# A change to a kernel

A Trainium2 kernel in raw Bass. Each change is traced through the code before it is run; then its result is given, and at the end why.

## The inputs

From the reference program:

~~~python
D_MODEL = 2048
BATCH = 1
SEQ = 256
DEPTH = 2
N_A_LAYERS = DEPTH // 2
N_B_LAYERS = DEPTH - N_A_LAYERS
MLA_HEADS = 16
Q_LORA = 512
KV_LORA = 512
QK_NOPE = 128
QK_ROPE = 64
QK_HEAD = QK_NOPE + QK_ROPE
V_HEAD = 128
MLA_WIDTH = MLA_HEADS * V_HEAD
A_IN_COLS = Q_LORA + KV_LORA + QK_ROPE + MLA_WIDTH
ROPE_THETA = 10000.0
Q_BLOCK = 128
DIL_GROUPS = ((128, 1), (512, 4), (2048, 16))
N_GROUPS = 3
DIL_HEADS = 16
DIL_HEAD_DIM = 128
DIL_WIDTH = DIL_HEADS * DIL_HEAD_DIM
B_Q_COLS = N_GROUPS * DIL_WIDTH
B_IN_COLS = B_Q_COLS + DIL_WIDTH
KV_SHARED_COLS = 2 * N_GROUPS * DIL_WIDTH
LOOKBACK = 128
BAND_BLK = 128
ALIBI_MAX = 8.0
EPS = 1e-6
NEG_INF = -1e30
kernel_name = "yoco_mla_dilated_alibi_hybrid"
_drawn_inputs = setup_inputs
def setup_inputs(seed: int = 0) -> dict:
    key = jax.random.key(seed)
    ks = jax.random.split(key, 20)
    f32 = jnp.float32
    def w(k, shape, fan_in):
        return jax.random.normal(k, shape, f32) * (fan_in ** -0.5)
    def gain(k, shape):
        return 1.0 + 0.02 * jax.random.normal(k, shape, f32)
    nA, nB = N_A_LAYERS, N_B_LAYERS
    return {
        "x": jax.random.normal(ks[0], (BATCH, SEQ, D_MODEL), f32),
        "a_ln": gain(ks[1], (nA, D_MODEL)),
        "a_w_in": w(ks[2], (nA, D_MODEL, A_IN_COLS), D_MODEL),
        "a_ln_q": gain(ks[3], (nA, Q_LORA)),
        "a_w_q_up": w(ks[4], (nA, Q_LORA, MLA_HEADS * QK_HEAD), Q_LORA),
        "a_ln_kv": gain(ks[5], (nA, KV_LORA)),
        "a_w_kv_up": w(ks[6], (nA, KV_LORA, MLA_HEADS * (QK_NOPE + V_HEAD)), KV_LORA),
        "a_q_norm": gain(ks[7], (nA, QK_HEAD)),
        "a_k_norm": gain(ks[8], (nA, QK_HEAD)),
        "a_w_o": w(ks[9], (nA, MLA_WIDTH, D_MODEL), MLA_WIDTH),
        "kv_ln": gain(ks[10], (D_MODEL,)),
        "kv_w": w(ks[11], (D_MODEL, KV_SHARED_COLS), D_MODEL),
        "kv_k_norm": gain(ks[12], (N_GROUPS, DIL_HEAD_DIM)),
        "b_ln": gain(ks[13], (nB, D_MODEL)),
        "b_w_in": w(ks[14], (nB, D_MODEL, B_IN_COLS), D_MODEL),
        "b_q_norm": gain(ks[15], (nB, N_GROUPS, DIL_HEAD_DIM)),
        "b_w_o": w(ks[16], (nB, DIL_WIDTH, D_MODEL), DIL_WIDTH),
    }
def setup_inputs(seed=0):
    import zlib
    import numpy as np
    out = dict(_drawn_inputs(seed))
    spreads = {}
    factors = {'a_ln': 8.0,
     'a_ln_q': 8.0,
     'a_ln_kv': 8.0,
     'a_q_norm': 8.0,
     'a_k_norm': 8.0,
     'kv_ln': 8.0,
     'kv_k_norm': 8.0,
     'b_ln': 8.0,
     'b_q_norm': 8.0}
    for name, (base, spread) in spreads.items():
        noise = np.random.default_rng([zlib.crc32(name.encode()), seed]).standard_normal(out[name].shape)
        drawn = base * np.exp(spread * noise) if base else spread * noise
        out[name] = __import__('jax').numpy.asarray(drawn.astype(out[name].dtype))
    for name, factor in factors.items():
        out[name] = (out[name] * factor).astype(out[name].dtype)
    return out
~~~

## The kernel

This version passes the check below. Parts that the changes do not touch are left out, as marked.

~~~python
from contextlib import ExitStack
import numpy as np
import concourse.bass as bass
from concourse import mybir
F32 = mybir.dt.float32
F32R = mybir.dt.float32r
ALU = mybir.AluOpType
ACT = mybir.ActivationFunctionType
AX_X = mybir.AxisListType.X
P = 128
HP = P // 2
SEQ = 256
D = 2048
KC = D // P
TILES = SEQ // P
HEADS = 16
PAIRS = HEADS // 2
LORA = 512
LC = LORA // P
ROPE = 64
# ... lines 21 to 27 left out
STEP = 2 * 512
SET_UPS = 2 + 2
MLA_STEPS = 8
Q_STEP = 2 * 384
# ... lines 32 to 39 stand in the diff
B_QUARTERS = B_STEPS // 2
MLA_FILL_0 = 3
OUT_A_FILL_0 = MLA_FILL_0 + 3 * PAIRS
B_FILL_0 = OUT_A_FILL_0 + 4
# ... lines 44 to 47 left out
Q01, K01, K2V0, V12, Q2GATE = range(5)
B_CHAINS = [(Q01, 3, 4), (K01, 7, 4), (K2V0, 11, 2), (Q2GATE, 19, 2)]
MLA_CHAIN_0 = 2
B_CHAIN_0 = MLA_CHAIN_0 + 2 * PAIRS
# ... lines 52 to 54 left out
UNITS = 4
# ... lines 56 to 63 left out
def mla_units(i, s, later):
    return [(i - back, back % 2, stage, s + 8 * (back - 1) - 3 - stage)
            for back in (2, 1) if back <= later
            for stage in (3, 2, 1, 0) if 0 <= s + 8 * (back - 1) - 3 - stage < UNITS]
def b_round(i, k):
# ... lines 69 to 74 stand in the diff
GAIN_COLS = {}
_at = 0
for _n, _w in (("a_ln", KC), ("kv_ln", KC), ("b_ln", KC), ("ln_q", LC), ("ln_kv", LC), ("q_nope", 1), ("k_nope", 1),
# ... lines 78 to 87 left out
    _at += _w
N_MLA_CONSTS = CONST_COLS["sin"][1]
# ... lines 90 to 96 stand in the diff
            return ctx.enter_context(nc.sbuf_tensor(name, shape, dt))
        def sem(name):
            return ctx.enter_context(nc.semaphore(name))
# ... lines 100 to 104 left out
        xa = split_pair("xa", [P, KC, SEQ])
# ... lines 106 to 111 left out
        k_per = sb("k_per", [P, TILES, ROPE])
        pe_sq = sb("pe_sq", [P, TILES, ROPE])
        pe_ss = sb("pe_ss", [P, TILES])
# ... lines 115 to 117 left out
        gate = sb("gate", [P, 2, TILES, 2 * P])
# ... lines 119 to 135 left out
        r_half = sb("r_half", [P, TILES])
# ... lines 137 to 140 left out
        acc = ctx.enter_context(nc.psum_tensor("acc", [P, 2, TILES, 512], F32))
        score = ctx.enter_context(nc.psum_tensor("score", [P, 512], F32))
        turn = ctx.enter_context(nc.psum_tensor("turn", [P, 512], F32))
        pv_bank = ctx.enter_context(nc.psum_tensor("pv_bank", [P, 512], F32))
# ... lines 145 to 160 left out
        k_pe = cst("k_pe").rearrange("p (t d) -> p t d", t=TILES)
# ... lines 162 to 200 left out
        slot_used = sem("slot_used")
# ... lines 202 to 217 left out
        rows_ready = sem("rows_ready")
        turn_full = sem("turn_full")
        turn_read = sem("turn_read")
        rot_step = sem("rot_step")
        pe_T_ready = sem("pe_T_ready")
        pe_turned = sem("pe_turned")
        pe_ready = sem("pe_ready")
        pe_sums = sem("pe_sums")
        pe_rotated = sem("pe_rotated")
        pe_squares = sem("pe_squares")
        v_act = sem("v_act")
        v_dve = sem("v_dve")
        tables = sem("tables")
        gate_tanh = sem("gate_tanh")
        gate_step = sem("gate_step")
        gate_done = sem("gate_done")
# ... lines 234 to 238 left out
        pv_ready = sem("pv_ready")
        og_ready = sem("og_ready")
# ... lines 241 to 253 left out
        def _(sp):
            def load_x(m):
                sp.dma_start(x_two(m), xT[:, 2 * m:2 * m + 2]).then_inc(x_loaded[m], 16)
            def load(n, static_n, src, width):
                s = static_n % RING
                if static_n >= RING:
                    sp.wait_ge(lo_ready, step_count(n, static_n) - (RING - 1))
                sp.dma_start(raw[:, s, 0:width], src).then_inc(raw_full[s], 16)
            load_x(0)
            sp.dma_start(gain[:], gains).then_inc(gains_loaded, 16)
            load_x(1)
            for n in range(1, 2 * 8):
# ... lines 266 to 268 left out
                if n == 7:
                    sp.dma_start(ident[:], identity).then_inc(loaded, 16)
                    sp.dma_start(phase[:, 0:N_MLA_CONSTS], consts).then_inc(loaded, 16)
# ... lines 272 to 287 stand in the diff
            with sp.Fori(0, PAIRS) as i:
                for s in range(B_STEPS):
                    load((i, B_STEPS), B_0 + s, w_b[i, s], STEP)
# ... lines 291 to 293 left out
            for j in range(OUT_FILLS):
                for t, signal in enumerate((h_half, h_ready)):
                    sp.wait_ge(signal, OUT_FILLS + j + 1)
                    sp.dma_start(out_tok[:, t, 512 * j:512 * j + 512], h[:, t, 512 * j:512 * j + 512]).then_inc(stored, 16)
            sp.wait_ge(stored, 32 * OUT_FILLS)
        @block.gpsimd
        def _(pool):
# ... lines 301 to 340 left out
        def _(act):
            def highs(n, static_n, width=STEP, count=2):
                for k in range(count):
                    m = n + k if isinstance(n, int) else n
                    sn = static_n + k
                    s = sn % RING
                    if sn >= RING:
                        act.wait_ge(slot_used, step_count(m, sn) - (RING - 1))
                    if isinstance(m, int):
                        act.wait_ge(raw_full[s], 16 * (m // RING + 1))
                    else:
                        act.wait_ge(raw_full[s], m[0] * (16 * m[1] // RING) + 16 * (sn // RING + 1))
                    nc.scalar.activation(w[0][:, s, 0:width], raw[:, s, 0:width], ACT.Copy).then_inc(hi_ready, 1)
# ... lines 354 to 357 left out
            def stream_squares(j):
                act.wait_ge(h_ready, j + 1)
                for t in range(TILES):
                    last = nc.scalar.activation(rows[:, j % 2, t], h[:, t, 512 * j:512 * j + 512], ACT.Square,
                                                accum_out=h_ss[:, t, j:j + 1])
                last.then_inc(x_squares, 1)
            def stream_highs(dst, ln, m):
                act.wait_ge(h_turned, m + 1)
                for c in range(2):
                    last = nc.scalar.activation(dst[0][:, 2 * m + c], h_turned_to(m)[:, c], ACT.Copy,
                                                scale=gn(ln)[:, 2 * m + c:2 * m + c + 1])
# ... lines 369 to 372 left out
            def chain_squares(c, buf, steps, pair, width):
                act.wait_ge(slot_used, steps)
                nc.scalar.activation(rows[:, buf, :, 0:width], acc[:, pair, :, 0:width], ACT.Square)\
                    .then_inc(squares, 1)
# ... lines 377 to 383 left out
            def latent_highs(c, k):
                ln = gn("ln_kv" if c == 0 else "ln_q")
                act.wait_ge(turn_full, 2 * c + k + 1)
                for m in range(2):
                    last = nc.scalar.activation(lat[0][:, c, 2 * k + m], latent_bank(c, k)[:, m * SEQ:(m + 1) * SEQ],
                                                ACT.Copy, scale=ln[:, 2 * k + m:2 * k + m + 1])
                last.then_inc(lat_hi, 1)
# ... lines 391 to 402 left out
            act.dma_start(raw[:, 0, 0:STEP // 2], w_in[0, :, 0:STEP // 2]).then_inc(first_full, 16)
            act.dma_start(raw[:, 0, STEP // 2:STEP], w_in[0, :, STEP // 2:STEP]).then_inc(raw_full[0], 16)
# ... lines 405 to 410 left out
            nc.scalar.activation(half[:], half[:], ACT.Copy).then_inc(tables_loaded, 1)
            act.wait_ge(gains_loaded, 16)
            act.wait_ge(x_loaded[0], 16)
            nc.scalar.activation(xa[0][:, 0], x_chunk(0), ACT.Copy, scale=gn("a_ln")[:, 0:1]).then_inc(first_x_hi, 1)
            act.wait_ge(first_full, 16)
            nc.scalar.activation(w[0][:, 0, 0:STEP // 2], raw[:, 0, 0:STEP // 2], ACT.Copy).then_inc(first_hi, 1)
            nc.scalar.activation(xa[0][:, 1], x_chunk(1), ACT.Copy, scale=gn("a_ln")[:, 1:2]).then_inc(x_split, 1)
            act.wait_ge(raw_full[0], 16)
            nc.scalar.activation(w[0][:, 0, STEP // 2:STEP], raw[:, 0, STEP // 2:STEP], ACT.Copy).then_inc(hi_ready, 1)
            act.wait_ge(x_loaded[1], 16)
            nc.scalar.activation(xa[0][:, 2], x_chunk(2), ACT.Copy, scale=gn("a_ln")[:, 2:3]).then_inc(first_x_hi, 1)
            act.wait_ge(raw_full[1], 16)
            nc.scalar.activation(w[0][:, 1, 0:STEP // 2], raw[:, 1, 0:STEP // 2], ACT.Copy).then_inc(first_hi, 1)
            nc.scalar.activation(xa[0][:, 3], x_chunk(3), ACT.Copy, scale=gn("a_ln")[:, 3:4]).then_inc(x_split, 1)
            nc.scalar.activation(w[0][:, 1, STEP // 2:STEP], raw[:, 1, STEP // 2:STEP], ACT.Copy).then_inc(hi_ready, 1)
# ... lines 426 to 432 stand in the diff
                    token_squares(n - 7)
                if n == 11:
                    chain_squares(0, 0, 8, 0, LORA)
                if n == 12:
                    half_r(0)
                if n in (13, 14):
                    latent_highs(0, n - 13)
                if n == 15:
                    chain_squares(1, 1, 16, 1, LORA)
# ... lines 442 to 467 stand in the diff
            def mla_keys_turned(par, rnd):
                base = par * 768
# ... lines 470 to 481 left out
            def mla_attend(i, s, later):
                for pair, _, stage, u in mla_units(i, s, later):
                    if stage == 3:
                        unit_store(pair * UNITS + u, pair, u)
                    if stage == 1:
# ... lines 487 to 516 stand in the diff
                if k in H_SQUARES_AT:
                    stream_squares(H_SQUARES_AT.index(k))
# ... lines 519 to 524 left out
            def b_attend(i, s):
                if s == 1:
                    turned(b_round(i, 0), qT[:, 1024:1536], 512, q_gain[:, 2:3])
                for stage, u in b_units(s):
                    U = (i - 1) * UNITS + (B_UNIT_0 + u)
                    if stage == 3:
                        band_store((i - 1) * UNITS + u, i - 1, u)
                    if stage == 1:
                        if u:
                            act.wait_ge(out_made, (i - 1) * UNITS + u)
# ... lines 535 to 585 left out
            def turned_swapped(rnd, g):
                act.wait_ge(turn_full, rnd + 1)
                dst, src = (x.rearrange("p (a h k) -> p a h k", h=2, k=HP) for x in (kT[:, g * 512:(g + 1) * 512], turn[:]))
                for half in range(2):
                    last = nc.scalar.activation(dst[:, :, 1 - half], src[:, :, half], ACT.Copy,
                                                scale=gn("k_group")[:, g:g + 1])
# ... lines 592 to 609 left out
        def _(dve):
            def lows(n, static_n, width=STEP):
                s = static_n % RING
                dve.wait_ge(hi_ready, step_count(n, static_n) + 1)
                nc.vector.tensor_tensor(w[1][:, s, 0:width], raw[:, s, 0:width], w[0][:, s, 0:width].bitcast(F32),
                                        ALU.subtract).then_inc(lo_ready, 1)
# ... lines 616 to 624 left out
            def latent_lows(c, k):
                ln = gn("ln_kv" if c == 0 else "ln_q")
                dve.wait_ge(lat_hi, 2 * c + k + 1)
                for m in range(2):
                    last = nc.vector.scalar_tensor_tensor(
                        out=lat[1][:, c, 2 * k + m], in0=latent_bank(c, k)[:, m * SEQ:(m + 1) * SEQ],
                        scalar=ln[:, 2 * k + m:2 * k + m + 1], in1=lat[0][:, c, 2 * k + m].bitcast(F32),
                        op0=ALU.mult, op1=ALU.subtract)
                last.then_inc(turn_read, 1)
# ... lines 634 to 682 left out
            def band_mask(U, B, u, bias, iteration):
# ... lines 684 to 687 left out
                for rows_at, first in ((slice(0, HP), P), (slice(HP, P), 0)):
                    last = nc.vector.tensor_tensor_reduce(
                        out=prob[rows_at, u % 2, 0:BAND], in0=score[rows_at, first:first + BAND], in1=bias[rows_at],
                        scale=1.0, scalar=-3e38, op0=ALU.add, op1=ALU.max, accum_out=top[rows_at, u:u + 1])
# ... lines 692 to 695 left out
            def band_gate(U, u, g, gates_so_far):
                if u == 0:
                    dve.wait_ge(gate_done, gates_so_far)
                dve.wait_ge(den_ready, U + 1)
                nc.vector.tensor_scalar(og[:, u % 2], g, den_inv[:, u:u + 1], None, ALU.mult).then_inc(og_ready, 1)
# ... lines 701 to 711 left out
            def unit_out(U, u, g, gates_so_far):
                if u == 0:
                    dve.wait_ge(gate_done, gates_so_far)
                dve.wait_ge(den_ready, U + 1)
                if u >= 2:
                    dve.wait_ge(og_turned, U - 1)
                dve.wait_ge(pv_ready, U + 1)
                nc.vector.scalar_tensor_tensor(out=og[:, u % 2], in0=pv, scalar=den_inv[:, u:u + 1], in1=g,
                                               op0=ALU.mult, op1=ALU.mult).then_inc(og_ready, 1)
            def gates(k, dst, pair, col=0):
                dve.wait_ge(gate_tanh, k + 1)
                nc.vector.scalar_tensor_tensor(out=dst, in0=dst, scalar=1.0, in1=acc[:, pair, :, col:col + 256],
                                               op0=ALU.add, op1=ALU.mult).then_inc(gate_step, 1)
                dve.wait_ge(gate_step, k + 1)
                for t in range(TILES):
                    last = nc.vector.tensor_scalar(dst[:, t], dst[:, t], r_half[:, t:t + 1], None, ALU.mult)
                last.then_inc(gate_done, 1)
# ... lines 729 to 760 left out
            for m2, name in enumerate(("q_rope", "k_rope")):
# ... lines 762 to 767 left out
                last.then_inc(tables, 1)
            def rotate(which, src, dst, units, step):
                def table(m):
                    return ropes[:, which, m].rearrange("p (t u d) -> p t u d", t=TILES, u=1).broadcast_to([P, TILES, units, HALF])
                lo, hi = src[:, :, :, 0:HALF], src[:, :, :, HALF:ROPE]
                a, b = rot_a[:, :, 0:units], rot_b[:, :, 0:units]
                nc.vector.tensor_tensor(a[:, :, :, 0:HALF], lo, table(0), ALU.mult)
                nc.vector.tensor_tensor(b[:, :, :, 0:HALF], hi, table(3), ALU.mult)
                nc.vector.tensor_tensor(a[:, :, :, HALF:ROPE], hi, table(2), ALU.mult)
                nc.vector.tensor_tensor(b[:, :, :, HALF:ROPE], lo, table(1), ALU.mult).then_inc(rot_step, 1)
                dve.wait_ge(rot_step, step + 1)
                nc.vector.tensor_tensor(dst[:, :, :, 0:HALF], a[:, :, :, 0:HALF], b[:, :, :, 0:HALF], ALU.subtract)
                return nc.vector.tensor_tensor(dst[:, :, :, HALF:ROPE], a[:, :, :, HALF:ROPE], b[:, :, :, HALF:ROPE],
                                               ALU.add)
            def latent_rows(c):
# ... lines 783 to 789 stand in the diff
                if n == 12:
                    latent_rows(0)
                if n in (13, 14):
                    latent_lows(0, n - 13)
                if n == 15:
# ... lines 795 to 809 stand in the diff
                nc.vector.tensor_reduce(ss[:, 0, 0:4].rearrange("p (t u) -> p t u", t=TILES),
                                        rows[:, MLA_CHAIN_0 % 2, :, 0:256].rearrange("p t (u d) -> p t u d", u=2),
                                        AX_X, ALU.add).then_inc(sums, 1)
                dve.wait_ge(sums, c + 1)
                nc.vector.tensor_tensor(ss[:, 1, 0:4].rearrange("p (t u) -> p t u", t=TILES),
                                        ss[:, 0, 0:4].rearrange("p (t u) -> p t u", t=TILES),
                                        pe_ss[:].rearrange("p (t u) -> p t u", u=1).broadcast_to([P, TILES, 2]),
                                        ALU.add).then_inc(pe_sums, 1)
# ... lines 818 to 820 left out
            def mla_query_sums(i):
                c, buf = i * 2 + (MLA_CHAIN_0 + 1), (MLA_CHAIN_0 + 1) % 2
                dve.wait_ge(squares, c + 1)
                nc.vector.tensor_reduce(ss[:, 0, 0:4].rearrange("p (t u) -> p t u", t=TILES),
                                        rows[:, buf, :, 0:2 * QK].rearrange("p t (u d) -> p t u d", u=2),
                                        AX_X, ALU.add).then_inc(sums, 1)
                dve.wait_ge(sums, c + 1)
# ... lines 828 to 834 stand in the diff
                                        k_per[:].rearrange("p t (u d) -> p t u d", u=1)
# ... lines 836 to 842 stand in the diff
                dve.wait_ge(rot_step, i * 2 + 2)
                rope = rows[:, buf, :, 0:2 * QK].rearrange("p t (u d) -> p t u d", u=2)[:, :, :, P:QK]
                rotate(0, rope, rows[:, buf, :, 2 * QK:2 * QK + P].rearrange("p t (u d) -> p t u d", u=2), 2, i * 2 + 2)\
                    .then_inc(rows_ready, 1)
# ... lines 847 to 887 stand in the diff
                for t in range(TILES):
                    if h_0 and j == OUT_FILLS - 1 and not t:
                        dve.wait_ge(first_tile, 1)
                    else:
                        dve.wait_ge(slot_used, step_0 + OUT_FILL_END[j] + 1)
                    at = h[:, t, 512 * j:512 * j + 512]
# ... lines 894 to 900 stand in the diff
                    mla_query_rotate(PAIRS - 1)
                if k in OUT_FILL_END:
# ... lines 903 to 906 left out
                lows(OUT_A_0 + 4 + k, OUT_A_0 + 4 + k)
            def b_gates(i, s):
                for stage, u in b_units(s):
# ... lines 910 to 916 stand in the diff
                for stage, u in b_units(s):
                    U = (i - 1) * UNITS + (B_UNIT_0 + u)
# ... lines 919 to 922 left out
                    if stage == 0:
                        band_mask(U, (i - 1) * UNITS + u, u, alibi[:, u // 2, u % 2], i - 1)
            def b_rows(i, par, k):
                f, _, units = B_CHAINS[k]
# ... lines 927 to 933 stand in the diff
                for s in range(B_QUARTERS):
                    if attend:
# ... lines 936 to 949 left out
                    if s == 15:
                        dve.wait_ge(slot_used, i * B_STEPS + (B_0 + 32))
                        pair = (B_FILL_0 + par + V12) % 2
                        for dst, src, cols in band_values(pair, 1):
# ... lines 954 to 960 stand in the diff
            with dve.Fori(0, (PAIRS - 2) // 2) as t:
                b_pair(t * 2 + 2, 0, True)
# ... lines 963 to 973 left out
        def _(pe):
            def use_step(n, static_n):
                pe.wait_ge(lo_ready, step_count(n, static_n) + 1)
# ... lines 977 to 981 left out
            def project(n, static_n, count, pair, x, chunk_0, chunks, width, start, stop):
                for m in range(count):
                    slot = use_step(n + m if isinstance(n, int) else n, static_n + m)
                    for k in range(chunks):
                        first, final = m == 0 and k == 0, m == count - 1 and k == chunks - 1
                        for t in range(TILES):
                            last = three(acc[:, pair, t, 0:width],
                                         lambda a: x[a][:, chunk_0 + m * chunks + k, t * P:(t + 1) * P],
                                         lambda b: w[b][:, slot, k * width:(k + 1) * width],
                                         start and first, stop and final)
                    last.then_inc(slot_used, 1)
# ... lines 993 to 1038 left out
            for n in range(2):
# ... lines 1040 to 1054 left out
                last.then_inc(slot_used, 1)
# ... lines 1056 to 1065 left out
            slot = use_step(n, n)
            pe.wait_ge(rows_ready, 1)
            for c in range(KC):
# ... lines 1069 to 1074 stand in the diff
            for t in range(TILES):
# ... lines 1076 to 1081 stand in the diff
                for h in range(2):
                    for t in range(TILES):
                        nc.tensor.transpose(turn[:, h * SEQ + t * P:h * SEQ + (t + 1) * P],
# ... lines 1085 to 1089 left out
            def mla_score(U, par, u):
# ... lines 1091 to 1095 left out
                at = h * SEQ + t * P
# ... lines 1097 to 1104 left out
            def mla_attend(i, par, s, later):
                for pair, back, stage, u in mla_units(i, s, later):
                    rnd = mla_prob_round(i if back else i - 1, u)
                    U = pair * UNITS + u
                    if stage == 3:
                        unit_turn_out(U, u)
                    if stage == 2:
                        unit_pv(U, u, rnd, mla_values((par + back) % 2, u))
                    if stage == 1:
                        unit_turn(U, u, rnd, mla_keys_of(u))
                    if stage == 0:
                        if u == 0:
                            pe.wait_ge(turn_read, mla_round(i, 1))
# ... lines 1118 to 1144 stand in the diff
                    if s == 3:
                        mla_turn(i * 2 + MLA_CHAIN_0, MLA_CHAIN_0 % 2, mla_round(i, 1) if later else 4, og_bank, P, 2 * P)
# ... lines 1147 to 1155 stand in the diff
                    if q == 0:
                        if j >= 2:
# ... lines 1158 to 1169 left out
                        if final and (k, t) == (1, 0):
                            last.then_inc(first_tile, 1)
                    last.then_inc(slot_used, 1)
                    attend(at)
# ... lines 1174 to 1183 stand in the diff
                if u:
                    pe.wait_ge(mask_done, U)
# ... lines 1186 to 1210 left out
            def b_turn(i, k, rnd, blocks):
                pe.wait_ge(rows_ready, i * 4 + (B_CHAIN_0 + k + 1))
                buf = (B_CHAIN_0 + k) % 2
                turn_rows(rnd, [(rows[:, buf, t, (blocks + h) * P:(blocks + h + 1) * P], h * SEQ + t * P)
                                for h in range(2) for t in range(TILES)])
            def b_attend(i, s):
                if s == 1:
                    b_turn(i - 1, 3, b_round(i, 0), 0)
                for stage, u in b_units(s):
                    U = (i - 1) * UNITS + (B_UNIT_0 + u)
# ... lines 1221 to 1228 left out
            def accumulator_read(i, f, later_pair):
                rows = i * 4 + B_CHAIN_0
                if f == Q01 and later_pair:
                    pe.wait_ge(v_act, i * 2 + PAIRS)
# ... lines 1233 to 1239 stand in the diff
                    pe.wait_ge(rows_ready, rows + 1)
                elif f == V12:
                    pe.wait_ge(rows_ready, rows + 2)
                else:
                    pe.wait_ge(rows_ready, rows + 3)
# ... lines 1245 to 1272 left out
            def b_last(at):
                if at in B_LAST_SLOTS:
# ... lines 1275 to 1281 stand in the diff
    return w.reshape(k // (chunks * P), chunks, P, n).transpose(0, 2, 1, 3).reshape(k // (chunks * P), P, chunks * n)
def constants():
# ... lines 1284 to 1288 left out
    at = tok.reshape(TILES, P)
# ... lines 1290 to 1303 left out
def kernel(**inputs):
# ... lines 1305 to 1307 left out
    xT = a["x"][0].T.reshape(KC, P, SEQ).transpose(1, 0, 2)
    w_a = a["a_w_in"][0]
    lat, pe_cols, gate_cols = w_a[:, 0:2 * LORA], w_a[:, 2 * LORA:2 * LORA + ROPE], w_a[:, 2 * LORA + ROPE:]
    w_in = np.concatenate([slots(lat[:, LORA:], 2), slots(lat[:, 0:LORA], 2)])
# ... lines 1312 to 1318 stand in the diff
        fills = [slots(w[:, 512 * j:512 * j + 512], 2) for j in range(OUT_FILLS)]
        return np.stack([fills[j][q] for j, q in OUT_ORDER]).reshape(OUT_STEPS // 8, 8, P, STEP)
# ... lines 1321 to 1332 left out
    w_b = np.stack(pairs)
    def col(x, n):
        return x.reshape(n, P).T
    gains = np.concatenate([
        col(a["a_ln"][0], KC), col(a["kv_ln"], KC), col(a["b_ln"][0], KC), col(a["a_ln_q"][0], LC),
        col(a["a_ln_kv"][0], LC), col(a["a_q_norm"][0][0:P], 1), col(a["a_k_norm"][0][0:P], 1),
        col(a["kv_k_norm"], GROUPS), col(a["b_q_norm"][0], GROUPS),
        np.broadcast_to(a["a_q_norm"][0][P:], (P, ROPE)), np.broadcast_to(a["a_k_norm"][0][P:], (P, ROPE))], axis=1)
# ... lines 1341 to 1347 stand in the diff
    args = [nc.dram_tensor(k, x.shape, mybir.dt.from_np(x.dtype), kind="ExternalInput").ap()
            for k, x in arrays.items()]
    args.append(nc.dram_tensor("out_tok", (P, TILES, D), F32, kind="ExternalOutput").ap())
# ... lines 1351 to 1355 left out
~~~

## The check

Each version is built for the chip and then run in the instruction-level simulator with its race detector on. The run must end, and the outputs must be finite and agree with the reference within bounds. A version can fail by a data race, a semaphore race, a deadlock, NaN or inf, wrong values, a read of memory that it has not written, or a refusal by the build. The simulator fills memory that was never written with NaN and refuses most reads of bytes that still belong to an earlier tile. The race detector takes semaphore waits and drains, with what follows from them, as order. Queue order serves between TensorE's matmuls and transposes, except in the row-tile case below; on another engine it does not order a compute instruction's write after an earlier compute instruction's read, whatever the distance. It also counts as data races, when nothing orders them, two engines on one PSUM bank and 32-partition quadrant, reads included; two matmuls from different row tiles of one tiling mode into one bank and quadrant; and two Pool instructions in which different Q7 cores both read or both write the same 16 partitions, the cores being counted from each operand's start partition. A wait on an engine's compute instruction covers its earlier compute instructions. Most reads of SBUF or PSUM bytes last written under another tensor's name are refused, padding included.

## Change 1, to the kernel above

~~~diff
--- before.py
+++ after.py
@@ -32,8 +32,12 @@
 B_STEPS = 40
 OUT_STEPS = 32
 IN_STEPS = 2 * 8 + 1
-MLA_0 = IN_STEPS
-OUT_A_0 = MLA_0 + MLA_STEPS * PAIRS
+FIRST_GATES = 2
+MLA_0 = IN_STEPS + FIRST_GATES
+LAST_STEPS = MLA_STEPS - FIRST_GATES
+OUT_A_0 = MLA_0 + MLA_STEPS * (PAIRS - 1) + LAST_STEPS
+GATE_FILLS = PAIRS // 2
+KEYS_QUERIES, GATES = range(2)
 B_0 = OUT_A_0 + OUT_STEPS
 OUT_B_0 = B_0 + B_STEPS * PAIRS
 LAST = OUT_B_0 + OUT_STEPS
@@ -69,6 +73,8 @@
     return i * 10 + (B_ROUND_0 - 5) + k
 def b_units(s):
     return [(stage, s - 2 - stage) for stage in (3, 2, 1, 0) if 0 <= s - 2 - stage < UNITS]
+def after_pairs(k):
+    return (PAIRS - 1, 1, LAST_STEPS + k) if k < FIRST_GATES else (PAIRS, 0, k - FIRST_GATES)
 B_LAST_SLOTS = [0, 1, 3, 5, 7, 9, 11, 12, 13]
 def token_order():
     return np.arange(SEQ).reshape(HP, 2, TILES).transpose(2, 1, 0).reshape(-1)
@@ -90,7 +96,7 @@
 BAND = SEQ + P
 N_PHASE = 2 * TILES * BAND
 assert _at <= N_PHASE
-def build_program(nc, xT, x_later, x_tok, identity, consts, alibis, gains, w_in, w_pe, w_kv, w_gate, w_q, w_out_a, w_b, w_out_b, out_tok):
+def build_program(nc, xT, x_later, x_tok, identity, consts, alibis, gains, w_in, w_pe, w_kv, w_gate_first, w_gate, w_q, w_out_a, w_b, w_out_b, out_tok):
     ctx = ExitStack()
     with ctx:
         def sb(name, shape, dt=F32):
@@ -272,16 +278,22 @@
                 if 7 <= n < 7 + 2 * TILES:
                     sp.dma_start(tok_parts[n - 7], x_tok[n - 7]).then_inc(tok_loaded[n - 7], 16)
             load(16, 16, w_pe, KC * ROPE)
+            for n in range(IN_STEPS, MLA_0):
+                load(n, n, w_gate_first[n - IN_STEPS], STEP)
             for m in range(2 * TILES):
                 sp.wait_ge(tok_squares, m + 1)
                 sp.dma_start(tok_parts[m], x_later[m]).then_inc(res_loaded, 16)
-            with sp.Fori(0, PAIRS) as i:
-                for k in range(2):
-                    load((i, MLA_STEPS), MLA_0 + k, w_kv[i, k], STEP)
-                for k in range(4):
-                    load((i, MLA_STEPS), MLA_0 + 2 + k, w_gate[i, k], STEP)
-                for k in range(2):
-                    load((i, MLA_STEPS), MLA_0 + 6 + k, w_q[i, k], Q_STEP)
+            def mla_pair(i, steps):
+                for s in range(steps):
+                    if s < 2:
+                        load((i, MLA_STEPS), MLA_0 + s, w_kv[i, s], STEP)
+                    elif s in (4, 5):
+                        load((i, MLA_STEPS), MLA_0 + s, w_q[i, s - 4], Q_STEP)
+                    else:
+                        load((i, MLA_STEPS), MLA_0 + s, w_gate[i, s - 2 if s < 4 else s - 4], STEP)
+            with sp.Fori(0, PAIRS - 1) as i:
+                mla_pair(i, MLA_STEPS)
+            mla_pair(PAIRS - 1, LAST_STEPS)
             with sp.Fori(0, OUT_STEPS // 8) as j:
                 for q in range(8):
                     load((j, 8), OUT_A_0 + q, w_out_a[j, q], STEP)
@@ -426,7 +438,7 @@
             for n in range(2, 4):
                 x_highs(n)
                 highs(n, n, count=1)
-            for n in range(IN_STEPS):
+            for n in range(MLA_0):
                 if n + 4 < 8:
                     x_highs(n + 4)
                 if 7 <= n < 7 + 2 * TILES:
@@ -442,26 +454,33 @@
                 if n == 16:
                     act.wait_ge(slot_used, IN_STEPS)
                     nc.scalar.activation(pe_T, acc[0:ROPE, 0, 0, 0:SEQ], ACT.Copy).then_inc(pe_T_ready, 1)
+                if n == MLA_0 - 1:
+                    latent_highs(1, 0)
+                    latent_highs(1, 1)
+                    act.wait_ge(pe_turned, 1)
+                    for t in range(TILES):
+                        last = nc.scalar.activation(k_pe[:, t], score[:, t * ROPE:(t + 1) * ROPE], ACT.Copy,
+                                                    scale=r[:, t:t + 1])
+                    last.then_inc(pe_ready, 1)
+                    for t in range(TILES):
+                        last = nc.scalar.activation(pe_sq[:, t], score[:, t * ROPE:(t + 1) * ROPE], ACT.Square,
+                                                    scale=r[:, t:t + 1], accum_out=pe_ss[:, t:t + 1])
+                    last.then_inc(pe_squares, 1)
                 highs(n + 4, n + 4, KC * ROPE if n + 4 == 16 else STEP, count=1)
-            latent_highs(1, 0)
-            latent_highs(1, 1)
-            act.wait_ge(pe_turned, 1)
-            for t in range(TILES):
-                last = nc.scalar.activation(k_pe[:, t], score[:, t * ROPE:(t + 1) * ROPE], ACT.Copy,
-                                            scale=r[:, t:t + 1])
-            last.then_inc(pe_ready, 1)
-            for t in range(TILES):
-                last = nc.scalar.activation(pe_sq[:, t], score[:, t * ROPE:(t + 1) * ROPE], ACT.Square,
-                                            scale=r[:, t:t + 1], accum_out=pe_ss[:, t:t + 1])
-            last.then_inc(pe_squares, 1)
             def gate_tanhs(steps, par, pair, col=0):
                 act.wait_ge(slot_used, steps)
                 for t in range(TILES):
                     last = nc.scalar.activation(gate[:, par, t], acc[:, pair, t, col:col + 2 * P], ACT.Tanh,
                                                 scale=r_half[:, t:t + 1])
                 last.then_inc(gate_tanh, 1)
+            def mla_gate_tanhs(i):
+                act.wait_ge(slot_used, i * MLA_STEPS + (MLA_0 + 4))
+                for t in range(TILES):
+                    last = nc.scalar.activation(gate[:, :, t], acc[:, GATES, t].rearrange("p (r d) -> p r d", r=2),
+                                                ACT.Tanh, scale=r_half[:, t:t + 1])
+                last.then_inc(gate_tanh, 1)
             def mla_keys(i, par):
-                pair = (par + MLA_FILL_0) % 2
+                pair = KEYS_QUERIES
                 chain_squares(i * 2 + MLA_CHAIN_0, MLA_CHAIN_0 % 2, i * MLA_STEPS + (MLA_0 + 2), pair, 2 * P)
                 nc.scalar.activation(v[:, par * 512:par * 512 + 512].rearrange("p (t d) -> p t d", t=TILES),
                                      acc[:, pair, :, 2 * P:4 * P], ACT.Copy).then_inc(v_act, 1)
@@ -487,30 +506,33 @@
                         unit_turned(mla_prob_round(i, u), u, mla_keys_of(u))
                     if stage == 0:
                         unit_exp(pair * UNITS + u, u, mla_keys_of(u))
-            def mla_pair(i, par, later):
-                for s in range(MLA_STEPS):
+            def mla_pair(i, par, later, steps=MLA_STEPS):
+                for s in range(steps):
                     if s == 1:
                         mla_keys(i, par)
-                    if s == 7:
-                        chain_squares(i * 2 + (MLA_CHAIN_0 + 1), (MLA_CHAIN_0 + 1) % 2, i * MLA_STEPS + (MLA_0 + 8),
-                                      (par + MLA_FILL_0 + 2) % 2, 384)
+                    if s == 5:
+                        chain_squares(i * 2 + (MLA_CHAIN_0 + 1), (MLA_CHAIN_0 + 1) % 2, i * MLA_STEPS + (MLA_0 + 6),
+                                      KEYS_QUERIES, 384)
                     if s == 2 and later:
                         mla_queries_turned(1 - par, mla_round(i, 0))
                     if s == 3:
                         mla_keys_turned(par, mla_round(i, 1) if later else 4)
                     mla_attend(i, s, later)
-                    if s == 5:
-                        gate_tanhs(i * MLA_STEPS + (MLA_0 + 6), par, (par + MLA_FILL_0 + 1) % 2)
-                    highs((i, MLA_STEPS), MLA_0 + 4 + s, Q_STEP if s in (2, 3) else STEP, count=1)
+                    if s == 3 and par:
+                        mla_gate_tanhs(i)
+                    highs((i, MLA_STEPS), MLA_0 + 4 + s, Q_STEP if s < 2 else STEP, count=1)
             mla_pair(0, 0, 0)
             mla_pair(1, 1, 1)
-            with act.Fori(0, (PAIRS - 2) // 2) as t:
+            with act.Fori(0, (PAIRS - 4) // 2) as t:
                 mla_pair(t * 2 + 2, 0, 2)
                 mla_pair(t * 2 + 3, 1, 2)
+            mla_pair(PAIRS - 2, 0, 2)
+            mla_pair(PAIRS - 1, 1, 2, LAST_STEPS)
             for k in range(OUT_STEPS):
                 if k == 2:
                     mla_queries_turned(1, mla_round(PAIRS, 0))
-                mla_attend(PAIRS, k, 2)
+                i, _, s = after_pairs(k)
+                mla_attend(i, s, 2)
                 if k == 10:
                     act.wait_ge(mask_done, UNITS * PAIRS)
                     act.dma_start(phase[:], alibis).then_inc(loaded, 16)
@@ -783,7 +805,7 @@
                 dve.wait_ge(rms_ready, c + 1)
                 nc.vector.tensor_tensor(rows[:, c], acc[:, c], rms[:, 0:TILES].rearrange("p (t d) -> p t d", d=1)
                                         .broadcast_to([P, TILES, LORA]), ALU.mult).then_inc(rows_ready, 1)
-            for n in range(9, IN_STEPS):
+            for n in range(9, MLA_0):
                 if n == 11:
                     token_mean()
                     chain_sums(0, 0, 1, LORA, 0)
@@ -795,15 +817,16 @@
                     chain_sums(1, 1, 1, LORA, 0)
                 if n == 16:
                     latent_rows(1)
+                if n == MLA_0 - 1:
+                    latent_lows(1, 0)
+                    latent_lows(1, 1)
+                    dve.wait_ge(pe_ready, 1)
+                    dve.wait_ge(tables, 5)
+                    pe4 = k_pe.rearrange("p t (u d) -> p t u d", u=1)
+                    rotate(1, pe4, k_per[:].rearrange("p t (u d) -> p t u d", u=1), 1, 0).then_inc(pe_rotated, 1)
+                    dve.wait_ge(pe_rotated, 1)
+                    dve.wait_ge(pe_squares, 1)
                 lows(n + 4, n + 4, KC * ROPE if n + 4 == 16 else STEP)
-            latent_lows(1, 0)
-            latent_lows(1, 1)
-            dve.wait_ge(pe_ready, 1)
-            dve.wait_ge(tables, 5)
-            pe4 = k_pe.rearrange("p t (u d) -> p t u d", u=1)
-            rotate(1, pe4, k_per[:].rearrange("p t (u d) -> p t u d", u=1), 1, 0).then_inc(pe_rotated, 1)
-            dve.wait_ge(pe_rotated, 1)
-            dve.wait_ge(pe_squares, 1)
             def mla_key_sums(i):
                 c = i * 2 + MLA_CHAIN_0
                 dve.wait_ge(squares, c + 1)
@@ -828,7 +851,7 @@
                 nc.vector.tensor_scalar(ms[:, 0:4], ss[:, 0, 0:4], 1.0 / QK, EPS, ALU.mult, ALU.add)\
                     .then_inc(means, 1)
             def mla_key_rows(i, par):
-                c, pair, buf = i * 2 + MLA_CHAIN_0, (par + MLA_FILL_0) % 2, MLA_CHAIN_0 % 2
+                c, pair, buf = i * 2 + MLA_CHAIN_0, KEYS_QUERIES, MLA_CHAIN_0 % 2
                 dve.wait_ge(v_act, i + 1)
                 chain_rows(c, buf, pair, 2, P)
                 nc.vector.tensor_tensor(rows[:, buf, :, 256:384].rearrange("p t (u d) -> p t u d", u=2),
@@ -836,7 +859,7 @@
                                         .broadcast_to([P, TILES, 2, ROPE]),
                                         rms_of(2, ROPE), ALU.mult).then_inc(rows_ready, 1)
             def mla_query_rows(i, par):
-                c, pair, buf = i * 2 + (MLA_CHAIN_0 + 1), (par + MLA_FILL_0 + 2) % 2, (MLA_CHAIN_0 + 1) % 2
+                c, pair, buf = i * 2 + (MLA_CHAIN_0 + 1), KEYS_QUERIES, (MLA_CHAIN_0 + 1) % 2
                 chain_rows(c, buf, pair, 2, QK).then_inc(rot_step, 1)
             def mla_query_rotate(i):
                 buf = (MLA_CHAIN_0 + 1) % 2
@@ -847,41 +870,54 @@
             def mla_mask(i, u):
                 n = mla_keys_of(u)
                 unit_mask(i * UNITS + u, u, causal[:, SEQ - n:SEQ], n)
-            def mla_out(i, par, u):
-                unit_out(i * UNITS + u, u, gate[:, par, u % 2, (u // 2) * P:(u // 2 + 1) * P], i + 1)
-            def mla_attend(i, par, s, later):
+            def mla_out(i, par, u, gates_so_far):
+                unit_out(i * UNITS + u, u, gate[:, par, u % 2, (u // 2) * P:(u // 2 + 1) * P], gates_so_far)
+            def mla_gates(fill):
+                dve.wait_ge(gate_tanh, fill + 1)
+                for t in range(TILES):
+                    last = nc.vector.scalar_tensor_tensor(out=gate[:, :, t], in0=gate[:, :, t], scalar=1.0,
+                                                          in1=acc[:, GATES, t].rearrange("p (r d) -> p r d", r=2),
+                                                          op0=ALU.add, op1=ALU.mult)
+                last.then_inc(gate_step, 1)
+                dve.wait_ge(gate_step, fill + 1)
+                for t in range(TILES):
+                    last = nc.vector.tensor_scalar(gate[:, :, t], gate[:, :, t], r_half[:, t:t + 1], None, ALU.mult)
+                last.then_inc(gate_done, 1)
+            def mla_attend(i, par, s, later, fill):
                 for pair, back, stage, u in mla_units(i, s, later):
                     if stage == 3:
                         unit_low(pair * UNITS + u, pair, u)
                     if stage == 2:
-                        mla_out(pair, (par + back) % 2, u)
+                        mla_out(pair, (par + back) % 2, u, fill + par)
                     if stage == 1:
                         unit_den(pair * UNITS + u, u)
                     if stage == 0:
                         mla_mask(pair, u)
-            def mla_pair(i, par, later):
-                for s in range(MLA_STEPS):
+            def mla_pair(i, par, later, fill, steps=MLA_STEPS):
+                for s in range(steps):
                     if s == 2:
                         mla_key_rows(i, par)
-                        lows((i, MLA_STEPS), MLA_0 + 5)
-                    mla_attend(i, par, s, later)
-                    if s == 0 and later:
-                        mla_query_rows(i - 1, 1 - par)
-                        lows((i, MLA_STEPS), MLA_0 + 3)
-                        mla_query_rotate(i - 1)
+                        lows((i, MLA_STEPS), MLA_0 + 5, Q_STEP)
+                    if s == 4 and par:
+                        mla_gates(fill)
+                    mla_attend(i, par, s, later, fill)
                     if s == 1:
                         mla_key_sums(i)
                     if s == 6:
-                        gates(i, gate[:, par], (par + MLA_FILL_0 + 1) % 2)
-                    if s == 7:
+                        mla_query_rows(i, par)
+                        lows((i, MLA_STEPS), MLA_0 + 9)
+                        mla_query_rotate(i)
+                    if s == 5:
                         mla_query_sums(i)
                     elif s != 1:
-                        lows((i, MLA_STEPS), MLA_0 + 4 + s, Q_STEP if s in (2, 3) else STEP)
-            mla_pair(0, 0, 0)
-            mla_pair(1, 1, 1)
-            with dve.Fori(0, (PAIRS - 2) // 2) as t:
-                mla_pair(t * 2 + 2, 0, 2)
-                mla_pair(t * 2 + 3, 1, 2)
+                        lows((i, MLA_STEPS), MLA_0 + 4 + s, Q_STEP if s == 0 else STEP)
+            mla_pair(0, 0, 0, 0)
+            mla_pair(1, 1, 1, 0)
+            with dve.Fori(0, (PAIRS - 4) // 2) as t:
+                mla_pair(t * 2 + 2, 0, 2, t + 1)
+                mla_pair(t * 2 + 3, 1, 2, t + 1)
+            mla_pair(PAIRS - 2, 0, 2, GATE_FILLS - 1)
+            mla_pair(PAIRS - 1, 1, 2, GATE_FILLS - 1, LAST_STEPS)
             def add_stream(j, step_0, fill_0, h_0):
                 if not h_0 and j == 0:
                     dve.wait_ge(res_loaded, 16 * 2 * TILES)
@@ -894,7 +930,8 @@
                     nc.vector.tensor_tensor(at, acc[:, (fill_0 + j) % 2, t], at, ALU.add)\
                         .then_inc((h_half, h_ready)[t], 1)
             for k in range(OUT_STEPS):
-                mla_attend(PAIRS, 0, k, 2)
+                i, par, s = after_pairs(k)
+                mla_attend(i, par, s, 2, i // 2)
                 if k == 0:
                     mla_query_rows(PAIRS - 1, 1)
                     lows(OUT_A_0 + 3, OUT_A_0 + 3)
@@ -910,7 +947,7 @@
                     if stage == 1:
                         U = (i - 1) * UNITS + (B_UNIT_0 + u)
                         unit_den(U, u)
-                        band_gate(U, u, gate[:, 0, u % 2, (u // 2) * P:(u // 2 + 1) * P], i + PAIRS)
+                        band_gate(U, u, gate[:, 0, u % 2, (u // 2) * P:(u // 2 + 1) * P], i + GATE_FILLS)
             def b_attend(i, s, par_before):
                 if s == 0:
                     b_rows(i - 1, par_before, 3)
@@ -927,7 +964,7 @@
                 if f == K2V0:
                     dve.wait_ge(v_act, i * 2 + (PAIRS + 1))
                 if f == Q2GATE:
-                    dve.wait_ge(gate_tanh, i + (PAIRS + 1))
+                    dve.wait_ge(gate_tanh, i + (GATE_FILLS + 1))
                 chain_rows(i * 4 + (B_CHAIN_0 + k), (B_CHAIN_0 + k) % 2, (B_FILL_0 + par + f) % 2, units, P)\
                     .then_inc(rows_ready, 1)
             def b_pair(i, par, attend):
@@ -954,7 +991,7 @@
                             last = nc.vector.tensor_scalar(dst, acc[src, pair, 1, cols], r[src, 1:2], None, ALU.mult)
                         last.then_inc(v_dve, 1)
                     if s == 19:
-                        gates(i + PAIRS, gate[:, 0], (B_FILL_0 + par + Q2GATE) % 2, 2 * P)
+                        gates(i + GATE_FILLS, gate[:, 0], (B_FILL_0 + par + Q2GATE) % 2, 2 * P)
                     lows((i, B_STEPS), B_0 + 5 + 2 * s)
             b_pair(0, 0, False)
             b_pair(1, 1, True)
@@ -1069,6 +1106,10 @@
                 last = three(acc[0:ROPE, 0, 0, 0:SEQ], lambda a: w[a][:, slot, c * ROPE:(c + 1) * ROPE],
                              lambda b: xa[b][:, c], c == 0, c == KC - 1)
             last.then_inc(slot_used, 1)
+            def mla_gate(n, static_n, g):
+                project(n, static_n, 1, GATES, xa, 2 * (g % 8), 2, 512, g % 8 == 0, g % 8 == 7)
+            pe.wait_ge(rows_ready, 2)
+            mla_gate(IN_STEPS, IN_STEPS, 0)
             latent_turn(1, 0)
             latent_turn(1, 1)
             pe.wait_ge(pe_T_ready, 1)
@@ -1076,6 +1117,7 @@
                 last = nc.tensor.transpose(score[:, t * ROPE:(t + 1) * ROPE], pe_T[:, t * P:(t + 1) * P],
                                            ident[0:ROPE, 0:ROPE])
             last.then_inc(pe_turned, 1)
+            mla_gate(IN_STEPS + 1, IN_STEPS + 1, 1)
             def mla_turn(c, buf, rnd, rope_bank, head_step, rope_0):
                 pe.wait_ge(rows_ready, c + 1)
                 pe.wait_ge(turn_read, rnd)
@@ -1118,27 +1160,22 @@
                         mla_score(U, (par + back) % 2, u)
             def mla_queries_turned(i, par, rnd):
                 mla_turn((i - 1) * 2 + (MLA_CHAIN_0 + 1), (MLA_CHAIN_0 + 1) % 2, rnd, pv_bank, QK, 2 * QK)
-            def mla_pair(i, par, later):
+            def mla_pair(i, par, later, steps=MLA_STEPS):
                 n = (i, MLA_STEPS)
-                fill = par + MLA_FILL_0
-                for s in range(MLA_STEPS):
-                    if s == 0:
-                        if later:
-                            pe.wait_ge(gate_step, i)
-                        else:
-                            pe.wait_ge(rows_ready, 2)
-                    if s == 2:
-                        if later:
-                            pe.wait_ge(rot_step, i * 2)
-                    if s == 6:
+                for s in range(steps):
+                    if s == 0 and later:
+                        pe.wait_ge(rot_step, i * 2)
+                    if s == 4:
                         pe.wait_ge(rows_ready, i * 2 + (MLA_CHAIN_0 + 1))
                         pe.wait_ge(v_act, i + 1)
+                    if s == 6 and par:
+                        pe.wait_ge(gate_step, i // 2 + 1)
                     if s < 2:
-                        project(n, MLA_0 + s, 1, fill % 2, latents[0], 2 * s, 2, 512, s == 0, s == 1)
-                    elif s < 6:
-                        project(n, MLA_0 + s, 1, (fill + 1) % 2, xa, 4 * (s - 2), 4, 256, s == 2, s == 5)
+                        project(n, MLA_0 + s, 1, KEYS_QUERIES, latents[0], 2 * s, 2, 512, s == 0, s == 1)
+                    elif s in (4, 5):
+                        project(n, MLA_0 + s, 1, KEYS_QUERIES, latents[1], 2 * (s - 4), 2, 384, s == 4, s == 5)
                     else:
-                        project(n, MLA_0 + s, 1, fill % 2, latents[1], 2 * (s - 6), 2, 384, s == 6, s == 7)
+                        mla_gate(n, MLA_0 + s, 4 * i + (s if s < 4 else s - 2))
                     if s == 2 and later:
                         mla_queries_turned(i, par, mla_round(i, 0))
                     mla_attend(i, par, s, later)
@@ -1147,9 +1184,11 @@
             latents = [tuple(x[:, c] for x in lat) for c in range(2)]
             mla_pair(0, 0, 0)
             mla_pair(1, 1, 1)
-            for t in range((PAIRS - 2) // 2):
+            for t in range((PAIRS - 4) // 2):
                 mla_pair(t * 2 + 2, 0, 2)
                 mla_pair(t * 2 + 3, 1, 2)
+            mla_pair(PAIRS - 2, 0, 2)
+            mla_pair(PAIRS - 1, 1, 2, LAST_STEPS)
             def out_projection(step_0, fill_0, before, h_0, units, attend):
                 for at, (j, q) in enumerate(OUT_ORDER):
                     n = fill_0 + j
@@ -1174,10 +1213,11 @@
             def mla_last(at):
                 if at == 2:
                     mla_queries_turned(PAIRS, 0, mla_round(PAIRS, 0))
-                mla_attend(PAIRS, 0, at, 2)
+                i, par, s = after_pairs(at)
+                mla_attend(i, par, s, 2)
                 if at in H_TURNED_AT:
                     stream_turned(H_TURNED_AT.index(at))
-            out_projection(OUT_A_0, OUT_A_FILL_0, [[(gate_step, PAIRS)], [(rows_ready, B_CHAIN_0)]], 0, 0, mla_last)
+            out_projection(OUT_A_0, OUT_A_FILL_0, [[(gate_step, GATE_FILLS)], [(rows_ready, B_CHAIN_0)]], 0, 0, mla_last)
             B_X = {Q01: xb, K01: xa, K2V0: xa, V12: xa, Q2GATE: xb}
             def b_score(U, u):
                 h, t = u // 2, u % 2
@@ -1233,7 +1273,7 @@
                     pe.wait_ge(v_dve, i)
                 elif f == K01 and later_pair:
                     pe.wait_ge(rows_ready, rows)
-                    pe.wait_ge(gate_step, i + PAIRS)
+                    pe.wait_ge(gate_step, i + GATE_FILLS)
                 elif f in (Q01, K01):
                     pe.wait_ge(h_ready, 3 + f)
                 elif f == K2V0:
@@ -1275,7 +1315,7 @@
                     b_attend(PAIRS, B_LAST_SLOTS.index(at))
             out_projection(OUT_B_0, OUT_B_FILL_0,
                            [[(v_act, 3 * PAIRS), (v_dve, PAIRS)],
-                            [(rows_ready, B_CHAIN_0 + 4 * PAIRS), (gate_step, 2 * PAIRS)]],
+                            [(rows_ready, B_CHAIN_0 + 4 * PAIRS), (gate_step, PAIRS + GATE_FILLS)]],
                            OUT_FILLS, B_UNIT_0, b_last)
 def slots(w, chunks):
     k, n = w.shape
@@ -1312,7 +1352,9 @@
     w_pe = slots(pe_cols, KC)[0]
     kv_up = a["a_w_kv_up"][0].reshape(LORA, PAIRS, 2, 2, P).transpose(0, 1, 3, 2, 4)
     w_kv = np.stack([slots(kv_up[:, i].reshape(LORA, 512), 2) for i in range(PAIRS)])
-    w_gate = np.stack([slots(gate_cols[:, i * 256:(i + 1) * 256], 4) for i in range(PAIRS)])
+    gate_steps = np.concatenate([slots(gate_cols[:, i * 512:(i + 1) * 512], 2) for i in range(GATE_FILLS)])
+    w_gate_first = gate_steps[0:FIRST_GATES]
+    w_gate = np.concatenate([gate_steps[FIRST_GATES:], gate_steps[0:FIRST_GATES]]).reshape(PAIRS, 4, P, STEP)
     q_up = a["a_w_q_up"][0].reshape(LORA, PAIRS, 2 * QK)
     w_q = np.stack([slots(q_up[:, i], 2) for i in range(PAIRS)])
     def out_slots(w):
@@ -1341,7 +1383,7 @@
     x_tok, x_later = (x.reshape(TILES, P, 2, D // 2).transpose(0, 2, 1, 3).reshape(2 * TILES, P, D // 2)
                       for x in (a["x"][0], a["x"][0][token_order()]))
     arrays = {"xT": xT, "x_later": x_later, "x_tok": x_tok, **constants(), "gains": gains, "w_in": w_in, "w_pe": w_pe, "w_kv": w_kv,
-              "w_gate": w_gate, "w_q": w_q, "w_out_a": out_slots(a["a_w_o"][0]), "w_b": w_b,
+              "w_gate_first": w_gate_first, "w_gate": w_gate, "w_q": w_q, "w_out_a": out_slots(a["a_w_o"][0]), "w_b": w_b,
               "w_out_b": out_slots(a["b_w_o"][0])}
     arrays = {f"in_{k}": np.ascontiguousarray(x) for k, x in arrays.items()}
     nc = bacc.Bacc("TRN2", target_bir_lowering=False, num_devices=1)
~~~

### Trace

1. Hunks in order.
- Constants: `MLA_0` goes 17 to 19. `LAST_STEPS` is 6. `OUT_A_0` is 19+56+6 = 81, as before (17+64). `GATE_FILLS` is 4. `after_pairs(k)` maps tail slots to (pair, parity, s).
- SP: two early gate loads, new order per pair (kv, gate, q, gate), last pair of six steps.
- ACT: latent/rope work moved to n = 18; tanh over both gate halves on odd pairs; query squares at s = 5; tail indexed by `after_pairs`.
- DVE: same moves; query rows at s = 6; `mla_gates` at s = 4 of odd pairs; new `gate_done` counts; tail by `after_pairs`.
- PE: `mla_gate` into acc pair 1, keys and queries in pair 0; new waits; tail by `after_pairs`.
- B phase: `PAIRS` becomes `GATE_FILLS` in gate counts.
- Host: gate weights as 32 steps of 512 columns, two split off.

2. Do weights meet their chunks? Fill f has g = 8f..8f+7. `w_gate` row i holds steps 4i+2..4i+5. SP sends `w_gate[i, 0]`, `[i, 1]` at s = 2, 3 and `[i, 2]`, `[i, 3]` at s = 6, 7; PE uses `4 * i + (s if s < 4 else s - 2)`: 4i+2, 4i+3, 4i+4, 4i+5. Pair 1 s = 3 is g = 7 (stop), s = 6 is g = 8 (start). Pair 7 s = 3 is g = 31. Columns 0..255 of a fill belong to the even pair, matching `"p (r d) -> p r d"`. Correct.

3. Are all lows issued, at the right width? Per pair: +4 (s=0, Q), +5 (s=2, Q), +6, +7, +8, then +9 and +10 at s=6, +11 at s=7. Queries are +4 and +5; ACT has `Q_STEP if s < 2`. Last pair stops at +8, and the tail's `lows(OUT_A_0 + 3, ...)` is 56+9 from MLA_0. No gap and no double.

4. Startup: can it lock? PE step 17 needs lows(17), issued by DVE at n = 13, and `rows_ready` 2, at n = 16. Then latent turns release ACT at n = 18, which releases DVE at n = 18. No cycle. Pair 0 of acc is rewritten by keys only after `pe.wait_ge(pe_T_ready, 1)`. Query latents are read at step 23, whose lows follow `latent_lows(1, 1)`.

5. Accumulator pair 1: the last step of fill f is odd pair s = 3. ACT waits `slot_used` at `MLA_0 + 4`, DVE waits `gate_tanh`, and PE at s = 6 waits `gate_step` i//2+1: 1 at i = 1. The first out fill, 27 % 2 = 1, waits `gate_step` 4. Pair 0: PE s = 0 waits `rot_step` 2i, which query rows of i-1 reach (1 initial, 2 at query rows 0); s = 4 waits key rows and `v_act`. Closed.

6. Gate SBUF reuse: fill f+1 is written at pair 2f+3, s = 3; the last reader of fill f is unit 3 of pair 2f+1, on DVE at pair 2f+3, s = 0. Before the tanh ACT runs `mla_keys_turned`, for a round whose PE turn waits `rows_ready` of this pair's keys, issued by DVE at s = 2. The ACT body is left out, but it copies that turn. Counts `fill + par`: pair 1 gives 1, pair 2 gives 1, tail gives 4. B: `i + GATE_FILLS` matches throughout.

7. Tail schedule. `after_pairs(0)` = (7,1,6), `(1)` = (7,1,7), `(2)` = (8,0,0). The query turn of pair 7, though, remains at `if at == 2`, and on ACT at `if k == 2`. In `mla_pair` this turn runs at s = 2; in the old tail slot 2 was also s = 2 of index 8. Now slot 2 is s = 0. What differs between s = 0 and s = 2 of the units? From `mla_units`:
- s = 7 (slot 1), back 1: stage 3 u = 1, stage 2 u = 2, stage 1 u = 3.
- s = 0 (slot 2), back 2: stage 3 u = 2, stage 2 u = 3.
- s = 1 (slot 3): stage 3 u = 3.
So by s = 2 pair 6 is finished with PV, but at slot 2 it is not.

8. Does the query turn share memory with that? `mla_queries_turned` calls `mla_turn(..., rnd, pv_bank, QK, 2 * QK)`: its rope transposes write `pv_bank`. `unit_out` reads `in0=pv` on DVE after `pv_ready`; the definition of `pv` is left out, but its name and the bank's place it in `pv_bank`. In s = 2 position the order was: PE's stage 3 of u = 3 at s = 1 turns `og`, which `unit_out` of u = 3 makes, so the DVE read of `pv` came first.

9. At slot 2 now: PE at slot 1 did turn-out of u = 1, PV of u = 2 into `pv_bank`, turn of u = 3. Then comes project step 2, then the query turn, ahead of `mla_attend(i, par, s, 2)`. Is DVE's `unit_out` of pair 6, u = 2 (DVE slot 1) done? Among the waits on PE between:
- `pe.wait_ge(rows_ready, c + 1)`: the query rotate of pair 7, which DVE issues at k = 0, before slot 1's `unit_out`.
- `pe.wait_ge(turn_read, rnd)`: earlier rounds, the last being the probabilities of u = 3, copied by ACT at slot 1; that needs PE's turn of u = 3 and ACT's store of u = 1, neither of which needs `unit_out` of u = 2.
- step 2's `lo_ready`: lows(OUT_A_0 + 2) is MLA_0 + 8 of pair 7, at s = 4.
None covers it. The turn-out of u = 2, which does depend on that `og`, comes later, in slot 2's own attend.

10. Could a hidden wait save it? In `mla_turn` five lines after the opening of the first transpose are unseen; they must hold the rest of that transpose and the rope transposes, and the function takes no unit number to form such a wait. Even were `pv` and the rope in different columns, the Trainium skill's PSUM page says two engines on one bank and quadrant collide whatever the address. PE writes partitions 0 to 63 there while DVE reads all 128.

11. The same slot has a second hazard: PE's PV of u = 3 follows the query turn into `pv_bank`, while ACT reads the rope from it at k = 2. The waits in `unit_pv` are left out; the round it is given is the u = 3 probabilities, earlier than the query round. This adds to step 9.

12. Remaining: alibis overwrite `phase` at k = 10 behind `mask_done` 32; the last mask is now at k = 8, still earlier. Pair 7's stores end at k = 11, pair 6's at k = 3; `OUT_ORDER` and the out-projection waits are unseen, so nothing rests there.

13. Weighing: weights, counts, gates and startup hold. The query turn left at tail slot 2 while units moved two slots later removes the order between PE's write of `pv_bank` and DVE's read of it. This lack of order is on every schedule, and the detector should name it; wrong values would come only if timing overlaps, and nothing hangs. The forecast is a data race on `pv_bank` in the first out-projection.

Verdict before the run: it fails with a data race (chance of passing: 12 in 100).

### Result

The version failed with a data race.

~~~text
PsumBankConflict: PSUM bank conflict (core 0): PE WRITE(pv_bank) and the earlier DVE READ(pv_bank) both use PSUM bank 6, partitions 0-31, and nothing orders them: the earlier instruction is DVE instruction #431 and engine PE is only synchronized with DVE instructions through #428.
Prior Instruction I-3601 : DVE TensorScalarPtr wait:S[pv_ready]>=27 out=[dt.float32@og_set:[[256, 128], [1, 128]]] in=[dt.float32@pv_bank_set:[[512, 128], [1, 128]], dt.float32@den_inv_set+2:[[4, 128], [1, 1]], dt.float32@gate_set+128:[[1024, 128], [1, 128]]] op0=AluOpType.mult reverse0=False op1=AluOpType.mult reverse1=False apply_transpose=False is_tensor_scalar_addr=False is_scalar_tensor_tensor=True is_tensor_tensor_scan=False negate_second_output=False  update:S[og_ready]++1
Current Instruction I-6547 :  PE Matmult out=[dt.float32@pv_bank_set+128:[[512, 128], [1, 128]]] in=[dt.float32@ident_set:[[128, 128], [1, 128]], dt.float32@rows_set+1408:[[2048, 128], [1, 128]]] start_tensor_calc=True stop_tensor_calc=True is_transpose=True tile_size=(128, 128) tile_position=(0, 0) 
~~~

## Trying a fix

Steps 7 to 9 found it: `pv_ready` >= 27 marks pair 6, u = 2, DVE #431; PE's I-6547 transposes query rope from `rows_set+1408`, ordered only through #428. Both tail turns must return to s = 2, slot `FIRST_GATES + 2`, which also cures step 11.

~~~diff
--- before.py
+++ after.py
@@ -530,5 +530,5 @@
             mla_pair(PAIRS - 1, 1, 2, LAST_STEPS)
             for k in range(OUT_STEPS):
-                if k == 2:
+                if k == FIRST_GATES + 2:
                     mla_queries_turned(1, mla_round(PAIRS, 0))
                 i, _, s = after_pairs(k)
@@ -1212,5 +1212,5 @@
                     attend(at)
             def mla_last(at):
-                if at == 2:
+                if at == FIRST_GATES + 2:
                     mla_queries_turned(PAIRS, 0, mla_round(PAIRS, 0))
                 i, par, s = after_pairs(at)
~~~

At slot 4 the turn-out of pair 6's u = 3 has been issued at slot 3, so its `og` wait covers every DVE read of `pv`. Pair 7's first score is at slot 5, still after the turn, and the round order is unchanged. The risk is a left-out tail line: units now end at slot 11, which `OUT_ORDER` or `H_TURNED_AT` might not allow. `B_LAST_SLOTS` reaching 13 makes that unlikely. Chance of passing: 84 in 100.

The patched version passed the check.

The run confirms the new order and shows that the later turn neither deadlocks the tail nor upsets a left-out line; the patched version was not run on a chip. The patch cures the fault and moves both turns together, so neither edit is proven alone. The turn starts two slots later in the tail; no part of the change is lost. That the `og` wait covers the `pv` reads rests on the left-out `unit_turn_out`.

## Why change 1 failed

The deciding rule comes from the check and the PSUM page of the Trainium skill: two engines on one bank and quadrant conflict, even in disjoint columns, unless something orders them. Before the change slot 2 was s = 2, and PE had already turned out u = 3, likely behind that unit's `og`. A chip is exposed too: overlap raises `PSUM_COLLISION` and mostly corrupts the colliding reads (not run).

The trace in hindsight. The forecast was right, for the right cause. Steps 7 to 9 decided it.

Step 10, "PE writes partitions 0 to 63 there", is false: I-6547's output names 128 partitions.

The message settles two doubts: `pv` lies in `pv_bank`, and the query turn writes it. Steps 6, 8, 9, 10 and 11 leaned on left-out lines. Step 11's second hazard was not reported. The patched version lacks it: the PV of u = 3 stays at slot 2, before the turn, and slot 4 is s = 2, where `mla_units` gives no unit.

To carry over. When a software pipeline's tail is shifted by some slots, re-check every action keyed to a literal slot number. Where another engine's access to the same PSUM bank and quadrant, read or write, is not ordered against the action's own, move the action or add a wait. An action whose order still holds, like those at `k == 0` and `k == 10` here, may stay.
